# A change to a kernel

A Trainium2 kernel in raw Bass. Each change is traced through the code before it is run; then its result is given, and at the end why.

## The inputs

From the reference program:

~~~python
D_MODEL = 1024
BATCH = 1
SEQ = 256
DEPTH = 2
N_MIXERS = 4
N_PER_MIXER = tuple((DEPTH - m + N_MIXERS - 1) // N_MIXERS for m in range(N_MIXERS))
PLE_DIM = 256
ROPE_THETA = 10000.0
EPS = 1e-6
Q_BLOCK = 128
D_FF = (-((-8 * D_MODEL) // 3) + 255) // 256 * 256
GLA_HEADS = 4
GLA_DK = D_MODEL // 2
GLA_DV = D_MODEL
GLA_HK = GLA_DK // GLA_HEADS
GLA_HV = GLA_DV // GLA_HEADS
GLA_RANK = 16
GLA_TAU = 16.0
GLA_CHUNK = 64
GLA_IN = 2 * GLA_DK + 2 * GLA_DV + 2 * GLA_RANK
DIFF_HEAD_DIM = 64
DIFF_HEADS = D_MODEL // (2 * DIFF_HEAD_DIM)
DIFF_IN = 3 * D_MODEL
SSD_D_INNER = 2 * D_MODEL
SSD_HEAD_DIM = 64
SSD_HEADS = SSD_D_INNER // SSD_HEAD_DIM
SSD_GROUPS = 8
SSD_STATE = 128
SSD_CONV = 5
SSD_CHUNK = 128
SSD_CONV_DIM = SSD_D_INNER + 2 * SSD_GROUPS * SSD_STATE
SSD_IN = SSD_D_INNER + SSD_CONV_DIM + 2 * SSD_HEADS
DIL_PAIRS = ((128, 1), (512, 4), (2048, 16))
DIL_GROUPS = len(DIL_PAIRS)
DIL_HEADS = 16
DIL_HEAD_DIM = 64
DIL_WIDTH = DIL_HEADS * DIL_HEAD_DIM
def setup_inputs(seed=0):
    out = dict(first_inputs(seed))
    for name, value in second_inputs(seed + 1).items():
        if name != "x":
            out[name + "_2"] = value
    return out
def setup_inputs(seed=0):
    import zlib
    import numpy as np
    out = dict(_drawn_inputs(seed))
    spreads = {}
    factors = {'ple_norm': 4.369,
     'gla_b_gate_f': 8.0,
     'gla_b_gate_b': 8.0,
     'diff_lam_q1': 4.683,
     'diff_lam_k1': 6.922,
     'diff_lam_q2': 3.745,
     'diff_lam_k2': 6.36,
     'norm_g_2': 4.069,
     'q_norm_g_2': 8.0,
     'k_norm_g_2': 8.0}
    for name, (base, spread) in spreads.items():
        noise = np.random.default_rng([zlib.crc32(name.encode()), seed]).standard_normal(out[name].shape)
        drawn = base * np.exp(spread * noise) if base else spread * noise
        out[name] = jnp.asarray(drawn.astype(out[name].dtype))
    for name, factor in factors.items():
        out[name] = (out[name] * factor).astype(out[name].dtype)
    return out
~~~

## The kernel

This version passes the check below. Parts that the changes do not touch are left out, as marked.

~~~python
import math
from contextlib import ExitStack
import numpy as np
import concourse.bass as bass
from concourse import mybir
from concourse.alu_op_type import AluOpType as ALU
F32 = mybir.dt.float32
F32R = mybir.dt.float32r
U32 = mybir.dt.uint32
ACT = mybir.ActivationFunctionType
AXX = mybir.AxisListType.X
P = 128
SEQ, D = 256, 1024
TT = SEQ // P
KT = D // P
NW = 512
# ... lines 17 to 21 left out
HALF = D // 2
B = 32
MB_DIRECT = 8
GLA_H, GLA_HK, GLA_HV, GLA_C, GLA_R = 4, 128, 256, 64, 16
GLA_K = GLA_H * GLA_HK
DF_H, DF_HD = 8, 64
LAMBDA_INIT = 0.8 - 0.6 * math.exp(-0.3)
MB_H, MB_HD = 16, 64
CONV_K = 3
IN, OUT = KT // 2, [KT // 4] * 4
LAYER = [IN] * FT + [FKT // 2] * 2 + [IN, 1] * 2
TILES = [1] + [IN] * 6 + OUT + LAYER
GLA_IN, GLA_OUT, FFN_IN0 = 0, 7, 11
FFN_OUT0 = FFN_IN0 + FT
PLE0 = FFN_OUT0 + 2
DF_IN = PLE0 + 4
TILES += [IN] * 6 + OUT + LAYER
DF_OUT = DF_IN + 6
FFN_IN1 = DF_OUT + 4
FFN_OUT1 = FFN_IN1 + FT
PLE1 = FFN_OUT1 + 2
CV_IN = PLE1 + 4
TILES += [IN] * 8 + [IN] * 2
CV_OUT = CV_IN + 8
MB_IN = CV_OUT + 2
TILES += [IN] * 8 + OUT
MB_OUT = MB_IN + 8
END = [0]
for _n in TILES:
    END.append(END[-1] + _n)
UNITS = END[-1]
Z_COLS = 2 * GLA_R * KT
RAW, RING = 4, 8
Z_AT = 4
# ... lines 56 to 61 stand in the diff
def plan(first, tiles, steps, ends_first=False):
    base = END[first]
    found = [(base + u, 1, n, step, arg) for u, row in steps.items() for n, (step, arg) in enumerate(row)]
    found += [(END[first + t + 1], 0 if ends_first else 2, 0, "tile", t) for t in range(tiles)]
    return [(u, step, arg) for u, _, _, step, arg in sorted(found, key=lambda x: x[:3])]
GLA_ORDER = {
    "pe": (
        (4, "zT", 0), (5, "z4", 0), (7, "gates", 0), (11, "cumulate", 0), (11, "cumulate", 1), (14, "scores", 0),
        (17, "scores", 1), (17, "cross", 0), (17, "cross", 1), (18, "out", 0), (18, "out", 1), (22, "out", 2),
        (22, "out", 3), (23, "half", 0), (27, "half", 1),),
    "act": (
        (6, "expabs", 0), (7, "ln", 0), (9, "cumulate", 0), (10, "cumulate", 1), (13, "tile", 3), (17, "cross", 0),
        (17, "cross", 1), (18, "out", 0), (18, "tile", 4), (19, "out", 1), (21, "tile", 5), (23, "out", 2),
        (24, "out", 3), (25, "half", 0), (26, "tile", 6), (27, "half", 1),),
    "dve": (
        (4, "zT", 0), (4, "tile", 1), (5, "z4", 0), (5, "gates", 0), (7, "ln", 0), (9, "tile", 2),
        (10, "cumulate", 0), (11, "cumulate", 1), (13, "far", 0), (15, "scores", 0), (16, "far", 1),
        (16, "scores", 1), (19, "y", 0), (22, "y", 1), (24, "half", 0), (26, "y", 2), (26, "y", 3),
        (27, "half", 1),),
}
DF_ORDER = {
    "pe": (
        (1, "second", 0), (8, "qkT", 0), (11, "qkT", 1), (12, "qkT", 2), (13, "scores", 0), (13, "qkT", 3),
        (13, "scores", 1), (16, "scores", 2), (16, "aT", 0), (17, "qkT", 4), (18, "aT", 1), (18, "scores", 3),
        (19, "qkT", 5), (20, "qkT", 6), (20, "qkT", 7), (20, "scores", 4), (20, "aT", 2), (21, "scores", 5),
        (21, "av", 0), (21, "aT", 3), (21, "av", 1), (21, "scores", 6), (22, "scores", 7), (22, "aT", 4),
        (24, "pair", 0), (24, "av", 2), (24, "av", 3), (25, "aT", 5), (25, "av", 4), (25, "aT", 6), (25, "av", 5),
        (25, "aT", 7), (26, "pair", 1), (26, "av", 6), (26, "av", 7), (27, "pair", 2), (28, "pair", 3),),
    "act": (
        (4, "tile", 0), (8, "tile", 1), (9, "qkT", 0), (12, "qkT", 1), (12, "tile", 2), (12, "qkT", 2),
        (13, "qkT", 3), (14, "scores", 0), (15, "scores", 1), (16, "tile", 3), (16, "aT", 0), (16, "scores", 2),
        (17, "qkT", 4), (17, "aT", 1), (18, "scores", 3), (18, "qkT", 5), (19, "qkT", 6), (19, "qkT", 7),
        (20, "tile", 4), (20, "scores", 4), (20, "aT", 2), (20, "scores", 5), (20, "aT", 3), (21, "av", 1),
        (21, "scores", 6), (21, "aT", 4), (24, "scores", 7), (24, "pair", 0), (24, "tile", 5), (24, "av", 3),
        (24, "aT", 5), (25, "aT", 6), (26, "av", 5), (26, "aT", 7), (26, "pair", 1), (27, "av", 7), (28, "pair", 2),
        (28, "pair", 3),),
    "dve": (
# ... lines 99 to 103 left out
        (22, "soft", 6), (23, "pair", 0), (23, "osums", 1), (23, "soft", 7), (24, "norm", 1), (25, "osums", 2),
        (25, "pair", 1), (26, "norm", 2), (27, "osums", 3), (27, "norm", 3), (27, "pair", 2), (28, "pair", 3),),
# ... lines 106 to 148 left out
T_BANKS = (4, 5, 6, 7)
# ... lines 150 to 155 left out
class Count:
    def __init__(self, sem):
        self.sem, self.value, self.turn, self.rate = sem, {}, None, {}
# ... lines 159 to 161 left out
    def wait(self, eng, name, value):
        if self.turn is not None:
            eng.wait_ge(self.sem(name), self.turn * self.rate[name] + value)
        elif value > 0:
            eng.wait_ge(self.sem(name), value)
    def enter(self, turn, rate):
        self.turn, self.rate, self.before = turn, rate, dict(self.value)
    def leave(self, turns):
# ... lines 170 to 173 left out
        self.turn = None
def build(nc, stream, x, p, cols_d, rows_d, consts_d, wgate_d, out):
    ctx = ExitStack()
    with ctx:
# ... lines 178 to 180 left out
        def sem(name):
            if name not in sems:
                sems[name] = ctx.enter_context(nc.semaphore(name))
            return sems[name]
        bank = [ctx.enter_context(nc.psum_tensor(f"bank{b}", [P, NW], F32)) for b in range(8)]
        raw = sb("raw", [P, RAW, 2 * NW])
        whi = sb("whi", [P, RING, 2 * NW], F32R)
        wlo = sb("wlo", [P, RING, 2 * NW], F32R)
# ... lines 189 to 318 left out
        def _(sp):
# ... lines 320 to 332 left out
            SOURCE = list(range(UNITS))
            for tile in (GLA_OUT, DF_OUT, MB_OUT):
                n = END[tile]
                SOURCE[n + 1], SOURCE[n + 2] = n + 2, n + 1
            for tile in PAIRED:
                for n, (t, k) in enumerate(PAIR_ORDER):
                    SOURCE[END[tile] + n] = END[tile] + (KT // 2) * t + k
            SOURCE[END[CV_OUT] + 3], SOURCE[END[CV_OUT] + 4] = END[CV_OUT] + 4, END[CV_OUT] + 3
            def fetch(lo, hi):
                for n in range(lo, hi):
                    sp.wait_ge(sem("w_lo"), n - RAW + 1)
                    sp.dma_start(raw[:, n % RAW, :], stream[SOURCE[n]]).then_inc(sem(f"raw{n % RAW}"), 16)
            def upto(lo, hi):
                first, last = -(-lo // RAW), hi // RAW
                if last <= first:
                    fetch(lo, hi)
                    return
                fetch(lo, first * RAW)
                with sp.Fori(first, last) as i:
                    for u in range(RAW):
                        sp.wait_ge(sem("w_lo"), i * RAW + (u - RAW + 1))
                        sp.dma_start(raw[:, u, :], stream[i * RAW + u]).then_inc(sem(f"raw{u}"), 16)
                fetch(last * RAW, hi)
            def middle(n, tin):
                for t in range(FT):
# ... lines 358 to 367 left out
                    c.wait(sp, f"ffn_out{par}", c.value[f"ffn_out{par}"])
# ... lines 369 to 419 left out
            for n, (out_tile, tin) in enumerate(((GLA_OUT, FFN_IN0), (DF_OUT, FFN_IN1))):
                upto(done, END[out_tile])
                done = END[out_tile]
                done = second_blocks(2 * n, tin)
                fetch(done, done_at(tin) + 10)
                middle(n, tin)
                done = END[tin + FT] + 14
                done = half_blocks(n, tin + FT)
                done = gate_blocks(n, tin + FT + 2)
            done = second_blocks(4, CV_IN)
            fetch(done, done_at(CV_IN) + 10)
            for t in range(7):
                par, at = t % 2, done_at(CV_IN + t) + 10
                sp.wait_ge(sem("cv_blk"), t + 1)
                sp.dma_start(cv_dram[t], cblk[:, par, :]).then_inc(sem(f"cv_out{par}"), 16)
                fetch(at, at + 1)
                sp.wait_ge(sem(f"cv_out{par}"), 16 * (t // 2 + 1))
                if t >= 2:
                    sp.wait_ge(sem("cv_lhs"), t - 1)
                sp.dma_start(cland[:, par, :, :], cv_dram[t].rearrange("q n -> (q n)")
                             .rearrange("(i p w) -> p i w", i=P // B, p=P)).then_inc(sem(f"cv_land{par}"), 16)
                fetch(at + 1, done_at(CV_IN + t + 1) + 10)
            done = END[CV_IN + 8] + 10
            upto(done, END[MB_IN])
            done = max(done, END[MB_IN])
            done = second_blocks(5, MB_IN)
            for u, step, hd in mb_order("sp"):
                fetch(done, min(u + 10, UNITS))
                done = max(done, min(u + 10, UNITS))
                if step == "out":
                    sp.wait_ge(sem("mb_blk"), hd + 1)
                    sp.dma_start(mb_dram[hd], mblk[:, hd % 2, :]).then_inc(sem(f"mb_out{hd % 2}"), 16)
                elif step == "in":
                    sp.wait_ge(sem(f"mb_out{hd % 2}"), 16 * (hd // 2 + 1))
                    if hd >= 4:
                        sp.wait_ge(sem("mb_av"), hd // 2 - 1)
                    sp.dma_start(mpT[:, hd % 4, :].rearrange("p (i w) -> p i w", i=P // B),
# ... lines 457 to 468 stand in the diff
            def step(ins):
                ins.then_inc(sem("pool_step"), 1)
                c.wait(pool, "pool_step", c.up("pool_step"))
            def power(src, mean, dst, n, scale, eps=EPS):
                step(nc.gpsimd.tensor_scalar(mean, src, scale, eps, ALU.mult, ALU.add))
                return nc.gpsimd.tensor_tensor(dst, mean, neg_half[:, 0:n], ALU.pow)
            def row_norm(j):
                pool.wait_ge(sem("stats"), 4 * (j + 1))
                step(nc.gpsimd.tensor_tensor(ms[:, j, 0, :], stats[:, j, 0, :], stats[:, j, 1, :], ALU.add))
                power(ms[:, j, 0, :], ms[:, j, 1, :], rstd[:, j, :], TT, 1.0 / D).then_inc(sem("rstd"), 1)
            nc.gpsimd.memset(neg_half[:, :], -0.5).then_inc(sem("pool_step"), 1)
            c.wait(pool, "pool_step", c.up("pool_step"))
            row_norm(0)
            for hd in range(GLA_H):
                pool.wait_ge(sem("gla_sq"), TT * (hd + 1))
                both = slice(hd, TT * GLA_H, GLA_H)
                power(oss[:, 0, both], oss[:, 1, both], oss[:, 2, both], TT, 1.0 / GLA_HV)\
                    .then_inc(sem("gla_rstd"), 1)
            for j in (1, 2, 3):
                row_norm(j)
            def head_power(m, k, ss, dst, sig_ss, signal):
                pool.wait_ge(sem(sig_ss), TT * m + k + 1)
                nc.gpsimd.tensor_tensor(dst, ss[:, 0, k * 8:(k + 1) * 8], neg_half[:, 0:8], ALU.pow)\
                    .then_inc(sem(signal), 1)
            def df_onorm(n):
                pool.wait_ge(sem("df_oss"), n + 1)
                nc.gpsimd.tensor_tensor(dss[:, 2, 4 * n:4 * n + 4], dss[:, 1, 4 * n:4 * n + 4], neg_half[:, 0:4], ALU.pow)\
                    .then_inc(sem("df_orstd"), 1)
            for _, what, arg in df_order("pool"):
                if what == "sums":
                    for k in range(TT):
                        at = slice(k * 8, (k + 1) * 8)
                        dst = dqr[:, arg // 3, at] if arg in (0, 3) else dss[:, 2, at]
                        head_power(arg, k, dss, dst, "df_ss", "df_rstd")
# ... lines 503 to 510 left out
        def _(act):
# ... lines 512 to 514 left out
            def split_to(end):
                for u in range(pos[0], min(end, UNITS)):
                    c.wait(act, f"raw{u % RAW}", 16 * (u // RAW + 1))
                    if u >= RING:
                        c.wait(act, "w_used", u - RING + 1)
                    if u == 0:
                        A(wz[:, :, 0, :], raw[:, 0, 0:Z_COLS].rearrange("p (k n) -> p k n", k=KT), ACT.Copy)\
                            .then_inc(sem("w_hi"), 1)
                        continue
                    A(whi[:, u % RING, :], raw[:, u % RAW, :], ACT.Copy).then_inc(sem("w_hi"), 1)
                pos[0] = max(pos[0], min(end, UNITS))
            def lhs_hi(dst, gain, banks, kt0=None):
                kt0 = 2 * (banks[0] - T_BANKS[0]) if kt0 is None else kt0
                for n, b in enumerate(banks):
                    c.wait(act, "lhs_filled", c.up("lhs_filled"))
                    kt = kt0 + 2 * n
# ... lines 531 to 552 left out
            def squares(j, half):
                if j:
                    act.wait_ge(sem("h_new"), 4 * (j - 1) + 2 * (half + 1))
                for t in range(TT):
                    square(j, half, t)
            def square(j, half, t):
                c.wait(act, "stats", c.value.get("stats", 0))
                A(junk[:, :], h[:, t, half * HALF:(half + 1) * HALF], ACT.Square,
# ... lines 561 to 570 left out
            def evacuate(tile, j, dst, width, signal, func=ACT.Copy, scale=None):
                act.wait_ge(sem("rstd"), j + 1)
                c.wait(act, "w_used", done_at(tile))
# ... lines 574 to 587 left out
            A(whi[:, 1, 0:NW], raw[:, 1, 0:NW], ACT.Copy).then_inc(sem("w_hi_first"), 1)
            act.wait_ge(sem("raw1"), 16)
            A(whi[:, 1, NW:], raw[:, 1, NW:], ACT.Copy).then_inc(sem("w_hi"), 1)
# ... lines 591 to 606 left out
            for u, step, arg in gla_order("act"):
# ... lines 608 to 618 left out
                elif step == "cumulate":
                    for g in (2 * arg, 2 * arg + 1):
# ... lines 621 to 624 left out
                        for e, sign in enumerate((1.0, -1.0)):
# ... lines 626 to 630 left out
                elif step == "out":
                    act.wait_ge(sem("gla_head"), arg + 1)
                    for t in range(TT):
                        c.wait(act, "gla_sq", c.value.get("gla_sq", 0))
# ... lines 635 to 639 left out
            def ffn(n, src):
# ... lines 641 to 643 left out
                def tile(t):
                    split_to(done_at(t) + AHEAD)
                    c.wait(act, "w_used", done_at(t))
# ... lines 647 to 654 left out
                with act.Fori(0, turns) as i:
                    c.enter(i, {"w_used": 8, "w_hi": 8, "ffn_silu": 4, **{f"raw{r}": 32 for r in range(RAW)}})
# ... lines 657 to 680 left out
                for half in range(2):
                    t = tple + 2 * half
                    split_to(END[t + 1] + AHEAD - 2 * half)
                    c.wait(act, "w_used", END[t + 1])
# ... lines 685 to 706 left out
            def df_tile(t):
# ... lines 708 to 711 left out
                c.wait(act, "w_used", done_at(DF_IN + t))
# ... lines 713 to 756 left out
            for u, step, arg in df_order("act"):
# ... lines 758 to 768 left out
                elif step == "pair":
                    lhs_hi(X, lambda kt: cols[:, C_DF:C_DF + 1], (DF_Y_BANK[arg],), 2 * arg)
            ffn(1, Y)
            def conv_tile(t):
                split_to(done_at(t) + (3 if t == CV_IN else AHEAD))
                c.wait(act, "w_used", done_at(t))
# ... lines 775 to 783 left out
            with act.Fori(0, 2) as i:
                c.enter(i, {"w_used": 8, "w_hi": 8, "cv_act": 4, **{f"raw{r}": 32 for r in range(RAW)}})
# ... lines 786 to 791 left out
            def mb_tile(t):
                m = MB_QK.index(t) if t in MB_QK else None
                if m is not None:
                    act.wait_ge(sem("rstd"), 8)
                    c.wait(act, "w_used", done_at(MB_IN + t))
# ... lines 797 to 811 left out
            def mb_exp(hd):
# ... lines 813 to 817 left out
                for q in range(TT):
                    lo, hi = (0, P) if q == 0 else (P, 3 * P)
                    A(mp[:, hd % 4, lo:hi], ms2[:, hd % 2, lo:hi], ACT.Exp, bias=mstat[:, hd % 2, 2 + q:3 + q],
# ... lines 821 to 855 left out
            split_to(UNITS)
        @block.vector
        def _(dve):
# ... lines 859 to 861 left out
            def split_to(end):
                for u in range(pos[0], min(end, UNITS)):
                    c.wait(dve, "w_hi", u + 1)
                    if u == 0:
                        V.tensor_tensor(wz[:, :, 1, :], raw[:, 0, 0:Z_COLS].rearrange("p (k n) -> p k n", k=KT),
                                        wz[:, :, 0, :].bitcast(F32), ALU.subtract).then_inc(sem("w_lo"), 1)
                        continue
                    V.tensor_tensor(wlo[:, u % RING, :], raw[:, u % RAW, :],
                                    whi[:, u % RING, :].bitcast(F32), ALU.subtract).then_inc(sem("w_lo"), 1)
                pos[0] = max(pos[0], min(end, UNITS))
            def lhs_lo(dst, gain, banks, kt0=None):
                kt0 = 2 * (banks[0] - T_BANKS[0]) if kt0 is None else kt0
                for n, b in enumerate(banks):
                    c.wait(dve, "lhs_hi", c.up("lhs_hi"))
                    kt = kt0 + 2 * n
                    if gain is None:
                        V.tensor_tensor(dst[1][:, kt:kt + 2, :], bank[b][:, :].rearrange("p (k s) -> p k s", k=2),
                                        dst[0][:, kt:kt + 2, :].bitcast(F32), ALU.subtract)\
                            .then_inc(sem("lhs"), 1)
                        continue
# ... lines 882 to 885 left out
                    last.then_inc(sem("lhs"), 1)
            def norm_gain(j):
                return lambda kt: cols[:, C_NORM + j * KT + kt:C_NORM + j * KT + kt + 1]
            def residual(tile, half, end=None):
                end = END[tile + 1] if end is None else end
                split_to(end + AHEAD - 2)
                c.wait(dve, "w_used", end)
                for t in range(TT):
                    V.tensor_tensor(h[:, t, half * HALF:(half + 1) * HALF], h[:, t, half * HALF:(half + 1) * HALF],
                                    bank[2 * (tile % 2) + t][:, :], ALU.add).then_inc(sem("h_new"), 1)
            def second_blk(news):
                for q in range(2):
                    for t in range(TT):
                        if q == 0:
                            dve.wait_ge(sem("h_new"), news + t + 1)
                        at = slice(HALF + q * 2 * P, HALF + (q + 1) * 2 * P)
# ... lines 902 to 904 left out
            def second_lo(j, dst, r, base):
                split_to(base + 8)
                for q in range(2):
                    for k in range(2):
                        kt = 4 + 2 * q + k
                        dve.wait_ge(sem("g_hi"), 4 * r + 2 * q + k + 1)
                        for t in range(TT):
                            at = slice(t * P, (t + 1) * P)
                            part = sland[:, q, :, :].rearrange("p i (k t b) -> p k t i b", k=2, t=TT)[:, k, t]
                            last = V.scalar_tensor_tensor(dst[1][:, kt, at].rearrange("p (i b) -> p i b", b=B), part,
# ... lines 915 to 932 left out
            for part in (0, 32):
                for d in range(2):
                    V.tensor_copy(spread[part:part + 32, d * 64:(d + 1) * 64].rearrange("p (t n) -> p t n", t=TT)[:, :, 0:GLA_R],
                                  ident[part:part + 32, part + d * GLA_R:part + (d + 1) * GLA_R].unsqueeze(1)
# ... lines 937 to 998 left out
            for u, step, arg in gla_order("dve"):
# ... lines 1000 to 1012 left out
                elif step == "tile":
                    dve.wait_ge(sem("gla_zT"), 1)
                    dve.wait_ge(sem("w_used"), done_at(GLA_IN + arg))
# ... lines 1016 to 1051 left out
            def ffn(n, src):
                tin, tout, tple = layer(n)
                j = 3 * n + 1
                def product(t):
                    split_to(done_at(t) + AHEAD)
                    for k in range(TT):
                        c.wait(dve, "ffn_silu", c.up("ffn_silu"))
# ... lines 1059 to 1065 left out
                def blocks(t):
                    par = (t - tin) % 2
                    c.wait(dve, f"ffn_out{par}", c.value.get(f"ffn_out{par}", 0))
                    c.wait(dve, "ffn_mid", c.value["ffn_mid"])
# ... lines 1070 to 1079 left out
                def parts(t, kt, at):
# ... lines 1081 to 1085 left out
                    c.wait(dve, f"ffn_land{par}", c.up(f"ffn_land{par}", 16))
                    V.tensor_scalar(rows_of(0), src_ap, 1.0, None, ALU.mult).then_inc(sem("ffn_hi"), 1)
                    c.wait(dve, "ffn_hi", c.up("ffn_hi"))
# ... lines 1089 to 1097 left out
                with dve.Fori(0, turns) as i:
                    c.enter(i, {"w_hi": 8, "w_lo": 8, "ffn_silu": 4, "ffn_mid": 4, "ffn_hi": 2, "ffn_lhs": 2,
# ... lines 1100 to 1117 left out
                for t in range(TT):
                    dve.wait_ge(sem("h_new"), 12 * n + 4 + t + 1)
                    V.transpose(hblk[:, :].rearrange("p (f k t b) -> p t f k b", f=P // B, t=TT, b=B)[:, t],
                                h[:, t, 0:HALF].rearrange("p (k b f) -> p f k b", b=B, f=P // B)).then_inc(sem("h_blk"), 1)
# ... lines 1122 to 1135 left out
                for half in range(2):
# ... lines 1137 to 1139 left out
                    c.wait(dve, "w_used", END[t + 2])
# ... lines 1141 to 1143 left out
                    for k in range(TT):
                        dve.wait_ge(sem("ple_gated"), TT * (2 * n + half) + k + 1)
                        V.tensor_tensor(h[:, k, half * HALF:(half + 1) * HALF], h[:, k, half * HALF:(half + 1) * HALF],
                                        gated[:, k, :], ALU.add).then_inc(sem("h_new"), 1)
                        if half == 0:
                            dve.wait_ge(sem("h_new"), 12 * n + 8 + k + 1)
                            V.transpose(gblk[:, k, :].rearrange("p (f k b) -> p f k b", f=P // B, b=B),
                                        h[:, k, 0:HALF].rearrange("p (k b f) -> p f k b", b=B, f=P // B))\
# ... lines 1152 to 1176 left out
            for w in range(2):
                for m in range(2):
                    g = rows[:, (R_GQ, R_GK)[w] + m * DF_HD:(R_GQ, R_GK)[w] + (m + 1) * DF_HD]
                    lo, hi = m * DF_HD, (m + 1) * DF_HD
                    by = (1.0, DF_HD ** 0.5)[w]
                    V.scalar_tensor_tensor(rot[:, w, 0, :, lo:hi], cos, by, g.unsqueeze(1).to_broadcast([P, TT, DF_HD]),
                                           ALU.mult, ALU.mult)
                    V.scalar_tensor_tensor(rot[:, w, 1, :, lo:lo + HD2], sin[:, :, 0:HD2], by,
                                           g[:, HD2:DF_HD].unsqueeze(1).to_broadcast([P, TT, HD2]), ALU.mult, ALU.mult)
                    V.scalar_tensor_tensor(rot[:, w, 1, :, lo + HD2:hi], sin[:, :, HD2:DF_HD], by,
# ... lines 1187 to 1193 left out
            V.tensor_reduce(lam[:, 0:2], do[:, 0, 0:2 * DF_HD].rearrange("p (a e) -> p a e", a=2), AXX, ALU.add)\
                .then_inc(sem("df_lam"), 1)
            def head_sums(t, sq, ss, sig_sq, sig_ss, sig_rstd):
                for k in range(TT):
# ... lines 1198 to 1200 left out
                    V.tensor_reduce(ss[:, 0, k * 8:(k + 1) * 8], sq[:, k, :, :], AXX, ALU.add).then_inc(sem(sig_ss), 1)
# ... lines 1202 to 1207 left out
            def df_rope(t, k):
                w = (0, 1, 1, 0)[t]
                for k in (k,):
# ... lines 1211 to 1226 left out
                    V.tensor_tensor(xt, xt, dm2[:, k, :], ALU.add).then_inc(sem("df_rope"), 1)
# ... lines 1228 to 1245 left out
            def df_soft(hd):
# ... lines 1247 to 1253 left out
                for q in range(TT):
                    V.scalar_tensor_tensor(DF_P[hd][:, 0, q, :], DF_P[hd][:, 1, q, :], stt[:, q:q + 1],
                                           DF_P[hd][:, 0, q, :], ALU.mult, ALU.add).then_inc(sem("df_a"), 1)
            def df_osums(n):
                dve.wait_ge(sem("df_osq"), n + 1)
                V.tensor_reduce(dss[:, 1, 4 * n:4 * n + 4].rearrange("p (q a) -> p q a", q=TT),
                                osq[:, :, 2 * (n % 2):2 * (n % 2) + 2, :], AXX, ALU.add).then_inc(sem("df_oss"), 1)
# ... lines 1261 to 1270 left out
            for u, step, arg in df_order("dve"):
# ... lines 1272 to 1287 left out
                elif step == "pair":
# ... lines 1289 to 1292 left out
            def conv_product(t):
                split_to(done_at(t) + (3 if t == CV_IN else AHEAD))
                for k in range(TT):
                    c.wait(dve, "cv_act", c.up("cv_act"))
# ... lines 1297 to 1302 left out
            def conv_blocks(t):
                par = (t - CV_IN) % 2
                c.wait(dve, f"cv_out{par}", c.value.get(f"cv_out{par}", 0))
                c.wait(dve, "cv_prod", c.value["cv_prod"])
# ... lines 1307 to 1309 left out
            def conv_parts(t, blk, at, last=False):
                par = (t - CV_IN) % 2
                split_to(at + AHEAD)
                if last:
                    dve.wait_ge(sem("cv_T_filled"), 1)
                    part = [bank[T_BANKS[par]][:, m * SEQ:(m + 1) * SEQ].rearrange("p (t i b) -> p t i b", t=TT, b=B)
                            for m in range(2)]
                else:
                    c.wait(dve, f"cv_land{par}", c.up(f"cv_land{par}", 16))
                    part = [cland[:, par, :, :].rearrange("p i (m t b) -> p m t i b", m=2, t=TT)[:, m] for m in range(2)]
                def tap(k):
                    return cols[:, bass.ds(blk * CONV_K + (C_CONV + k), 1)]
                def step(ins):
                    ins.then_inc(sem("cv_step"), 1)
                    c.wait(dve, "cv_step", c.up("cv_step"))
                step(V.tensor_copy(cu[:, par, CONV_K - 1:].rearrange("p (t i b) -> p t i b", t=TT, b=B), part[0]))
                step(V.tensor_scalar(cc[:, 0, :], cu[:, par, 0:SEQ], tap(0), None, ALU.mult))
                step(V.scalar_tensor_tensor(cc[:, 1, :], cu[:, par, 1:SEQ + 1], tap(1), cc[:, 0, :],
                                            ALU.mult, ALU.add))
                step(V.scalar_tensor_tensor(cc[:, 2, :], cu[:, par, 2:SEQ + 2], tap(2), cc[:, 1, :],
                                            ALU.mult, ALU.add))
                step(V.tensor_tensor(*(cc[:, n, :].rearrange("p (t i b) -> p t i b", t=TT, b=B) for n in (3, 2)), part[1],
# ... lines 1332 to 1342 left out
            with dve.Fori(0, 2) as i:
                c.enter(i, {"w_hi": 8, "w_lo": 8, "cv_act": 4, "cv_prod": 4, "cv_step": 12, "cv_lhs": 2,
# ... lines 1345 to 1364 left out
            def mb_max(hd):
# ... lines 1366 to 1369 left out
                V.scalar_tensor_tensor(ms2[:, hd % 2, 0:3 * P], consts[:, K_DIST:K_DIST + 3 * P], slope,
                                       bank[4 + hd % 2][:, 0:3 * P], ALU.mult, ALU.add)\
# ... lines 1372 to 1391 left out
                V.tensor_tensor(z4, z4, mrec[:, :, 4 * g:4 * g + 4].unsqueeze(3).to_broadcast([P, TT, 4, MB_HD]),
                                ALU.mult).then_inc(sem("mb_zn"), 1)
            def mb_y(g):
                dve.wait_ge(sem("mb_zT_filled"), g + 1)
                if g < MB_GROUPS - 1:
                    dve.wait_ge(sem("mb_oT"), g + 1)
                else:
                    dve.wait_ge(sem("mb_av"), MB_PAIRS)
                    dve.wait_ge(sem("mb_zT"), 1)
                for k in range(2):
                    at = slice(k * SEQ, (k + 1) * SEQ)
                    oT, zT_ = (moT[:, 2 * g + k, :], bank[4 + g % 2][:, at]) if g < MB_GROUPS - 1 \
                        else (bank[7][:, at], mzT[:, at])
                    V.tensor_tensor(moT[:, 2 * g + k, :], oT, zT_, ALU.mult).then_inc(sem("mb_y"), 1)
            def mb_ylo(g):
                for k in (2 * g, 2 * g + 1):
                    dve.wait_ge(sem("mb_yhi"), k + 1)
                    V.tensor_tensor(Y[1][:, k, :], moT[:, k, :], Y[0][:, k, :].bitcast(F32), ALU.subtract)\
                        .then_inc(sem("mb_lhs"), 1)
            for u, step, arg in mb_order("dve"):
                split_to(u + AHEAD)
                if step == "sums":
                    head_sums(arg, msq65, mss, "mb_sq", "mb_ss", "mb_rstd")
                elif step == "unit":
                    dve.wait_ge(sem("mb_in"), TT * (MB_QK[arg] + 1))
                    head_unit(arg, arg, mtok, mss, "mb_rstd", "mb_unit", 1 + arg % 2)
                elif step == "max":
                    mb_max(arg)
                elif step == "blk":
                    mb_blocks(arg)
                elif step == "zn":
                    mb_zn(arg)
                elif step == "y":
                    mb_y(arg)
                elif step == "ylo":
# ... lines 1427 to 1436 stand in the diff
            T = nc.tensor
            free = {}
            def claim(b):
                if b in free:
                    c.wait(pe, *free[b])
            UPPER = {"lhs": ("lhs_hi", 1), "mb_lhs": ("mb_yhi", 1), "cv_lhs": ("cv_step", 6), "ffn_lhs": ("ffn_hi", 1)}
            def product(tile, lhs, signal, kt0=0, need=None, hooks=(), beside=None, part=None,
                        only=None, at=None, turned=False, inside=None):
                pair = 2 * (tile % 2)
                hooks = dict(hooks)
                n = TILES[tile]
                for k in range(n) if only is None else (only,):
                    u = END[tile] + k if at is None else at
                    if beside is not None:
                        beside(u)
                    if k in hooks:
                        hooks[k]()
                    if k == 0 and part != 1:
                        claim(pair)
                        claim(pair + 1)
                    fresh = None if need is None else need[kt0 // 2 + k]
                    upper = None if fresh is None else fresh[2] if len(fresh) == 3 else \
                        (UPPER[fresh[0]][0], UPPER[fresh[0]][1] * fresh[1]) if fresh[0] in UPPER else None
                    if u == 1:
                        pe.wait_ge(sem("x_first"), 1)
                        pe.wait_ge(sem("w_hi_first"), 1)
                    elif upper is not None:
                        c.wait(pe, *upper)
                    elif fresh is not None:
                        c.wait(pe, *fresh)
                    if u != 1:
                        c.wait(pe, "w_hi", u + 1)
                    terms = ((0, whi), (0, wlo), (1, whi))
# ... lines 1470 to 1481 stand in the diff
                        kt = kt0 + 2 * k + kk
                        last = T.matmul(bank[pair + t][:, :],
# ... lines 1484 to 1497 stand in the diff
                        inside(u)
                    if i == 2 and upper is not None:
                        c.wait(pe, *fresh[:2])
                    if i == 1:
                        c.wait(pe, "w_lo", u + 1)
                    for kk in range(2):
                        if u == 1 and i == 0 and kk == 1:
                            c.wait(pe, *upper)
                            c.wait(pe, "w_hi", 2)
                        for hd in range(GLA_H):
                            last = T.matmul(bank[pair + hd // 2][:, hd % 2 * SEQ:(hd % 2 + 1) * SEQ],
                                            w[:, u % RING, kk * NW + hd * P:kk * NW + (hd + 1) * P], lhs[a][:, kt + kk, :],
                                            start=k == kk == i == hd % 2 == 0, stop=k == n - 1 and kk == 1 and i == 1,
                                            skip_group_check=True)
                last.then_inc(sem("w_used"), 1)
            def lhs_T(src, banks, kt0=None):
                need = []
                kt0 = 2 * (banks[0] - T_BANKS[0]) if kt0 is None else kt0
                for n, b in enumerate(banks):
                    claim(b)
                    for k in range(2):
                        for t in range(TT):
                            kt = kt0 + 2 * n + k
                            last = T.transpose(bank[b][:, k * SEQ + t * P:k * SEQ + (t + 1) * P],
                                               src[:, t, kt * P:(kt + 1) * P], ident)
                    last.then_inc(sem("lhs_filled"), 1)
                    free[b] = ("lhs", c.up("lhs"))
                    need.append(free[b])
                return need
            def second_need(r):
                return [("g_lhs", 2 * r + q + 1, ("g_hi", 4 * r + 2 * q + 2)) for q in range(2)]
            def first_tiles(tile, lhs, signal, need, beside=None):
                for n, (t, k) in enumerate(PAIR_ORDER):
                    product(tile + t, lhs, signal if k == 3 else None, need=need if t == 0 else None,
                            beside=beside, only=k, at=END[tile] + n)
            def h_T(half, version):
                pe.wait_ge(sem("h_new"), 4 * (version - 1) + 2 * (half + 1))
                return lhs_T(h, (4, 5) if half == 0 else (6, 7))
            def parts(tile, lhs, need, beside, version=None):
                got = []
                for n, (t, k) in enumerate(((0, 0), (1, 0), (0, 1), (1, 1))):
                    product(tile + t, lhs, None, part=0, need=need if t == 0 else None, beside=beside,
                            only=k, at=END[tile] + n)
                for t in range(2):
                    hooks = [(1, lambda: got.extend(h_T(0, version)))] if version and t == 1 else ()
                    product(tile + 2 + t, lhs, "h_new", kt0=4, part=1, need=need if t == 0 else None, beside=beside,
                            hooks=hooks)
                return got
            def chained(tile, lhs, signal, version, need=None, hooks=()):
                got = []
                product(tile, lhs, signal, need=need, hooks=hooks)
                product(tile + 1, lhs, signal, hooks=[(2, lambda: got.extend(h_T(0, version)))])
                return got
            pe.wait_ge(sem("warm"), 1)
            for n in range(WARM):
                last = T.matmul(bank[1][:, 0:SEQ], warm[:, 0:P], warm[:, :], start=True, stop=True)
            last.then_inc(sem("w_used"), 1)
# ... lines 1555 to 1559 left out
            for n in range(KEEP):
                T.matmul(bank[1][:, 0:SEQ], warm[:, 0:P], warm[:, :], start=True, stop=True)
            need += [("lhs", n + 1) for n in range(1, KT // 2)]
            def z_product():
                claim(6)
                pe.wait_ge(sem("w_lo"), 1)
                pe.wait_ge(sem("lhs"), KT // 2)
                for kt in range(KT):
                    for a in range(2):
                        last = T.matmul(bank[6][0:4 * GLA_R, 0:SEQ], wz[:, kt, :, :].rearrange("p i n -> p (i n)"),
# ... lines 1570 to 1572 left out
            def z_factors():
                pe.wait_ge(sem("gla_diag"), 3)
                claim(4)
                for t in range(TT):
                    last = T.matmul(bank[4][:, t * P:(t + 1) * P], gtmp[:, 2, 0:P],
# ... lines 1578 to 1580 left out
            def z_spread():
# ... lines 1582 to 1584 left out
                claim(5)
                T.matmul(bank[5][:, 0:SEQ], spread[:, :], zT[:, :], start=True, stop=True)\
                    .then_inc(sem("gla_z4_filled"), 1)
                free[5] = ("gla_z4", 1)
            def pre_gates():
                pe.wait_ge(sem("gla_z4"), 1)
                pe.wait_ge(sem("wg_in"), 8 * 16)
                for g in range(4):
                    claim(T_BANKS[g])
                for g in range(4):
                    r = slice(32 * g, 32 * g + GLA_R + 1)
                    T.matmul(bank[T_BANKS[g]][:, :], zR[r, (g % 2) * P:(g % 2 + 1) * P], wg[r, :], start=True, stop=True)\
                        .then_inc(sem("gla_pre"), 1)
                    free[T_BANKS[g]] = ("gla_abs", g + 1)
            def cumulate(d):
                pe.wait_ge(sem("gla_la"), 4)
                pe.wait_ge(sem("consts_in"), 16)
                for g in (2 * d, 2 * d + 1):
                    claim(T_BANKS[g])
                    for k in range(2):
                        for t in range(TT):
                            hd = 2 * (g % 2) + k
                            last = T.matmul(bank[T_BANKS[g]][:, k * SEQ + t * P:k * SEQ + (t + 1) * P],
# ... lines 1608 to 1611 left out
            def gla_cross(d):
# ... lines 1613 to 1615 left out
                claim(b)
                for hd in range(GLA_H):
                    last = T.matmul(bank[b][:, hd * P:(hd + 1) * P], kD[:, d, hd * SEQ + GLA_C:hd * SEQ + 3 * GLA_C],
# ... lines 1619 to 1621 left out
            def gla_scores(t):
                pe.wait_ge(sem("gla_gated"), 6)
                for d in range(2):
                    claim(S_BANK[t][d])
                    for hd in range(GLA_H):
                        for half in range(2):
                            at = slice(hd * SEQ + t * P + half * GLA_C, hd * SEQ + t * P + (half + 1) * GLA_C)
                            to = hd * P + half * GLA_C
                            T.matmul(bank[S_BANK[t][d]][half * GLA_C:(half + 1) * GLA_C, to:to + GLA_C],
                                     kE[:, d, at], qE[:, d, at], start=True, stop=True, skip_group_check=True)
                pe.wait_ge(sem("gla_kD"), 6)
                for hd in range(GLA_H):
                    for d in range(2):
                        key, query = d * GLA_C, (1 - d) * GLA_C
                        k0 = hd * SEQ + GLA_EDGE[t] * GLA_C
                        q0 = hd * SEQ + t * P + query
                        last = T.matmul(bank[S_BANK[t][d]][key:key + GLA_C, hd * P + query:hd * P + query + GLA_C],
                                        kD[:, d, k0:k0 + GLA_C], qE[:, d, q0:q0 + GLA_C],
                                        start=True, stop=True, skip_group_check=True)
# ... lines 1641 to 1643 left out
            def gla_o(hd):
# ... lines 1645 to 1648 left out
                claim(b)
                for t in range(TT):
                    at = slice(t * GLA_HV, (t + 1) * GLA_HV)
                    T.matmul(bank[b][:, at], probs[:, t, hd * P:(hd + 1) * P],
# ... lines 1653 to 1655 left out
                    last = T.matmul(bank[b][:, at], cross[:, 1 - t, hd * P:(hd + 1) * P],
# ... lines 1657 to 1660 left out
            def gla_beside(u):
                if u == Z_AT:
                    z_product()
                for at, step, arg in gla_order("pe"):
                    if at != u:
                        continue
# ... lines 1667 to 1689 left out
            def ffn(n, src, got):
# ... lines 1691 to 1695 left out
                with pe.Fori(0, turns) as i:
                    c.enter(i, {"w_hi": 8, "w_lo": 8, "w_used": 8, "ffn_mid": 4})
# ... lines 1698 to 1706 left out
                product(tout, M, "h_new", need=need)
                product(tout + 1, M, "h_new")
# ... lines 1709 to 1718 left out
                c.up("h_new", 4)
                return half1
            half = ffn(0, X, got)
            def df_T(n):
# ... lines 1723 to 1727 left out
                claim(at)
                for k in range(2):
                    for tt in range(TT):
                        last = T.transpose(bank[at][:, k * SEQ + tt * P:k * SEQ + (tt + 1) * P],
# ... lines 1732 to 1734 left out
            def df_scores(hd):
                if hd % 2 == 0:
                    pe.wait_ge(sem("df_T"), (3, 4, 7, 8)[hd // 2])
                for b in DF_S_BANKS[hd]:
                    claim(b)
                for q in range(TT):
                    for m in range(2):
                        r = slice(m * DF_HD, (m + 1) * DF_HD)
                        last = T.matmul(bank[DF_S_BANKS[hd][m]][:, q * SEQ:(q + 1) * SEQ], dT[r, 0, hd, q * P:(q + 1) * P],
# ... lines 1744 to 1747 left out
            def df_aT(hd):
                pe.wait_ge(sem("df_a"), TT * (hd + 1))
                claim(6)
                for k in range(TT):
                    for q in range(TT):
                        last = T.transpose(bank[6][:, k * SEQ + q * P:k * SEQ + (q + 1) * P],
# ... lines 1754 to 1756 left out
            def df_av(hd):
# ... lines 1758 to 1761 left out
                if hd % 2 == 0:
                    claim(b)
                    free[b] = ("df_o", hd // 2 + 1)
                for q in range(TT):
                    for k in range(TT):
                        last = T.matmul(bank[b][:, q * SEQ + (hd % 2) * P:q * SEQ + (hd % 2 + 1) * P],
# ... lines 1768 to 1771 left out
            def df_beside(u):
                for at, step, arg in df_order("pe"):
                    if at != u:
                        continue
# ... lines 1776 to 1785 left out
                    elif step == "pair":
# ... lines 1787 to 1792 left out
            def cv_T(t):
                b = T_BANKS[(t - CV_IN) % 2]
                c.wait(pe, "cv_prod", TT * (t - CV_IN + 1))
                claim(b)
                for m in range(2):
                    for tt in range(TT):
                        last = T.transpose(bank[b][:, m * SEQ + tt * P:m * SEQ + (tt + 1) * P],
# ... lines 1800 to 1804 left out
            with pe.Fori(0, 2) as i:
                c.enter(i, {"w_hi": 8, "w_lo": 8, "w_used": 8, "cv_prod": 4})
# ... lines 1807 to 1818 left out
            product(CV_OUT, Y, "h_new", need=cv_need, only=3, at=out_at + 4)
            product(CV_OUT + 1, Y, None, only=1, at=out_at + 5)
            product(CV_OUT + 1, Y, None, only=2, at=out_at + 6, hooks=[(2, lambda: got.extend(h_T(0, 7)))])
            product(CV_OUT + 1, Y, "h_new", only=3, at=out_at + 7)
            def mb_T(m):
                pe.wait_ge(sem("mb_unit"), TT * (m + 1))
                for b in range(2):
                    claim(4 + b)
                    for k in range(2):
                        for tt in range(TT):
                            last = T.transpose(bank[4 + b][:, k * SEQ + tt * P:k * SEQ + (tt + 1) * P],
# ... lines 1830 to 1832 left out
            def mb_scores(i):
                if i % 4 == 0:
                    pe.wait_ge(sem("mb_T"), 4 * (i // 4 + 1))
                for m in range(2):
                    claim(4 + m)
                for q in range(TT):
                    for m in range(2):
                        r = slice(m * MB_HD, (m + 1) * MB_HD)
                        last = T.matmul(bank[4 + m][:, (0, P)[q]:(P, 3 * P)[q]], mT[r, 0, i, q * P:(q + 1) * P],
# ... lines 1842 to 1845 left out
            def mb_pT(hd):
                pe.wait_ge(sem("mb_exp"), TT * (hd + 1))
                claim(6)
                for n in range(3):
                    last = T.transpose(bank[6][:, n * P:(n + 1) * P], mp[:, hd % 4, n * P:(n + 1) * P], ident)
                last.then_inc(sem("mb_pT_filled"), 1)
                free[6] = ("mb_pT", hd + 1 - MB_DIRECT)
            def mb_av(i):
# ... lines 1854 to 1859 left out
                if i % 2 == 0:
                    claim(7)
                    free[7] = ("mb_oT", i // 2 + 1)
                c0 = i % 2 * SEQ
                for k in range(TT):
                    for m in range(2):
                        hd = 2 * i + m
                        last = T.matmul(bank[7][m * MB_HD:(m + 1) * MB_HD, c0 + k * P:c0 + SEQ],
# ... lines 1868 to 1870 left out
                                        start=k == 0, stop=True, skip_group_check=True)
                last.then_inc(sem("mb_av"), 1)
            def mb_zT(g):
                b = 4 + g % 2
                pe.wait_ge(sem("mb_zn"), g + 1)
                claim(b)
                for k in range(2):
                    for t in range(TT):
                        kt = 2 * g + k
                        last = T.transpose(bank[b][:, k * SEQ + t * P:k * SEQ + (t + 1) * P],
# ... lines 1881 to 1884 left out
            def mb_beside(u):
                for at, step, arg in mb_order("pe"):
                    if at != u:
                        continue
# ... lines 1889 to 1901 left out
            parts(MB_OUT, Y, halves, mb_beside)
# ... lines 1903 to 1910 left out
def _parts(w):
    return np.concatenate([_units(w[k:k + HALF], _plain(D)) for k in (0, HALF)])
# ... lines 1913 to 1922 left out
    half = DF_HD // 2
# ... lines 1924 to 1932 left out
def kernel(**inputs):
# ... lines 1934 to 1951 left out
    cols = np.concatenate(
        [g.reshape(-1, P).T for g in norms + [a["gla_g_out"][0], a["diff_g_sub"][0]]]
# ... lines 1954 to 1970 left out
~~~

## The check

Each version is built for the chip and then run in the instruction-level simulator with its race detector on. The run must end, and the outputs must be finite and agree with the reference within bounds. A version can fail by a data race, a semaphore race, a deadlock, NaN or inf, wrong values, a read of memory that it has not written, or a refusal by the build. The simulator fills memory that was never written with NaN and refuses most reads of bytes that still belong to an earlier tile.

## Change 1, to the kernel above

~~~diff
--- before.py
+++ after.py
@@ -56,6 +56,7 @@
 WARM, KEEP = 4, 2
 AHEAD = 6
 PAIRED = (FFN_IN0, FFN_IN1, CV_IN, MB_IN)
+LAST = ((0, 0, NW), (1, 0, NW // 2), (1, NW // 2, NW))
 PAIR_ORDER = ((0, 0), (0, 1), (1, 0), (1, 1), (0, 2), (0, 3), (1, 2), (1, 3))
 def done_at(tile):
     return END[tile + 1] + (2 if tile in PAIRED else 0)
@@ -457,12 +458,14 @@
                                  mb_dram[hd].rearrange("q n -> (q n)").rearrange("(i p w) -> p i w", i=P // B, p=P))\
                         .then_inc(sem(f"mb_land{hd // 2 % 2}"), 16)
             fetch(done, UNITS)
-            for half in range(2):
-                for t in range(TT):
-                    sp.wait_ge(sem("h_new"), 28 + 2 * half + t + 1)
-                    sp.dma_start(out[t * P:(t + 1) * P, half * HALF:(half + 1) * HALF],
-                                 h[:, t, half * HALF:(half + 1) * HALF]).then_inc(sem("out_done"), 16)
-            sp.wait_ge(sem("out_done"), 64)
+            for t in range(TT):
+                sp.wait_ge(sem("h_new"), 28 + t + 1)
+                sp.dma_start(out[t * P:(t + 1) * P, 0:HALF], h[:, t, 0:HALF]).then_inc(sem("out_done"), 16)
+            for n, (t, lo, hi) in enumerate(LAST):
+                sp.wait_ge(sem("h_new"), 30 + n + 1)
+                sp.dma_start(out[t * P:(t + 1) * P, HALF + lo:HALF + hi], h[:, t, HALF + lo:HALF + hi])\
+                    .then_inc(sem("out_done"), 16)
+            sp.wait_ge(sem("out_done"), 16 * (TT + len(LAST)))
         @block.gpsimd
         def _(pool):
             c = Count(sem)
@@ -1427,10 +1430,15 @@
                     mb_ylo(arg)
             split_to(UNITS)
             residual(MB_OUT + 2, 0)
-            for t in range(TT):
-                dve.wait_ge(sem("last"), t + 1)
-                V.tensor_tensor(h[:, t, HALF:], h[:, t, HALF:], bank[2 * ((MB_OUT + 3) % 2) + t][:, :], ALU.add)\
-                    .then_inc(sem("h_new"), 1)
+            pair = 2 * ((MB_OUT + 3) % 2)
+            dve.wait_ge(sem("w_used"), UNITS - 1)
+            V.tensor_tensor(h[:, 1, HALF:], h[:, 1, HALF:], bank[pair + 1][:, :], ALU.add).then_inc(sem("h_part"), 1)
+            dve.wait_ge(sem("h_part"), 1)
+            for n, (t, lo, hi) in enumerate(LAST):
+                b = pair if t == 0 else (pair + 2) % 4 + n - 1
+                dve.wait_ge(sem("last"), n + 1)
+                V.tensor_tensor(h[:, t, HALF + lo:HALF + hi], h[:, t, HALF + lo:HALF + hi], bank[b][:, 0:hi - lo],
+                                ALU.add).then_inc(sem("h_new"), 1)
         @block.tensor
         def _(pe):
             c = Count(sem)
@@ -1470,12 +1478,14 @@
                     if turned:
                         turned_unit(u, pair, k, kt0 + 2 * k, lhs, upper, fresh, n, inside)
                         continue
+                    if u == UNITS - 1:
+                        last_unit(u, pair, k, kt0 + 2 * k, lhs, n)
+                        continue
                     order = [(t, kk, i) for t in range(TT) for kk in range(2) for i in range(3)]
-                    if u != UNITS - 1:
-                        order.sort(key=lambda x: x[2])
+                    order.sort(key=lambda x: x[2])
                     for turn, (t, kk, i) in enumerate(order):
                         a, w = terms[i]
-                        if turn == (1 if u == UNITS - 1 else 4):
+                        if turn == 4:
                             c.wait(pe, "w_lo", u + 1)
                         if turn == 8 and upper is not None:
                             c.wait(pe, *fresh[:2])
@@ -1484,14 +1494,23 @@
                                         lhs[a][:, kt, t * P:(t + 1) * P],
                                         w[:, u % RING, kk * NW:(kk + 1) * NW],
                                         start=part != 1 and k == kk == i == 0,
-                                        stop=part != 0 and k == n - 1 and kk == 1 and i == 2)
-                        if u == UNITS - 1 and kk == 1 and i == 2:
-                            last.then_inc(sem("last"), 1)
-                    if u != UNITS - 1:
-                        last.then_inc(sem("w_used"), 1)
+                                        stop=part != 0 and kk == 1 and i == 2 and (k == n - 1 or (u == UNITS - 2 and t == 1)))
+                    last.then_inc(sem("w_used"), 1)
                 if signal is not None:
                     for t in range(TT):
                         free[pair + t] = (signal, c.up(signal))
+            def last_unit(u, pair, k, kt, lhs, n):
+                c.wait(pe, "w_lo", u + 1)
+                for m, (t, lo, hi) in enumerate(LAST):
+                    b = pair if t == 0 else (pair + 2) % 4 + m - 1
+                    if t:
+                        claim(b)
+                    for kk in range(2):
+                        for i, a, w in ((0, 0, whi), (1, 0, wlo), (2, 1, whi)):
+                            last = T.matmul(bank[b][:, 0:hi - lo], lhs[a][:, kt + kk, t * P:(t + 1) * P],
+                                            w[:, u % RING, kk * NW + lo:kk * NW + hi],
+                                            start=t == 1 and kk == i == 0, stop=kk == 1 and i == 2)
+                    last.then_inc(sem("last"), 1)
             def turned_unit(u, pair, k, kt, lhs, upper, fresh, n, inside):
                 for i, a, w in ((0, 0, whi), (2, 1, whi), (1, 0, wlo)):
                     if i == 2 and inside is not None:
~~~

### Trace

1. The hunks in order.
- Hunk 1 adds `LAST`: pieces (t, lo, hi) = (0, 0, 512), (1, 0, 256), (1, 256, 512).
- Hunk 2 (SP): five output DMAs instead of four; waits `h_new` 29 to 33; final `out_done` 80.
- Hunk 3 (DVE): one add of `bank[pair + 1]` behind `w_used`, new semaphore `h_part`, three adds behind `last`.
- Hunk 4 (PE): unit `UNITS - 1` goes to `last_unit`; the sort and `turn == 4` become unconditional.
- Hunk 5 (PE): new `stop` clause, unconditional `w_used` increment, and `last_unit`, which writes three banks and increments `last`.

2. Tile numbers. `TILES` opens with 1 + 6 + 4 = 11 entries, so `FFN_IN0` = 11. FT is left out; D_FF = 2816 suggests 11. Summing: `DF_IN` = 11 + FT + 6, `FFN_IN1` = `DF_IN` + 10, `CV_IN` = `FFN_IN1` + FT + 6 = 33 + 2·FT, `MB_IN` = `CV_IN` + 10, `MB_OUT` = 51 + 2·FT. `MB_OUT` is odd for any FT. `MB_OUT + 3` is even, so `pair` = 0: banks 0 and 1. `MB_OUT + 2` and `MB_OUT` use banks 2 and 3. `(pair + 2) % 4 + m - 1` gives bank 2 for m = 1 and bank 3 for m = 2, on PE and DVE alike.

3. The units of `parts(MB_OUT, ...)`, with U = `UNITS`. Units U-8 to U-5 are part 0 on tiles `MB_OUT` (banks 2, 3) and `MB_OUT + 1` (banks 0, 1), with `start` at k = 0. Units U-4 and U-3 are `MB_OUT + 2`, part 1, banks 2, 3. Units U-2 and U-1 are `MB_OUT + 3`, banks 0, 1, with `kt0=4`, so `last_unit` gets kt = 6 and reads kt 6 and 7.

4. Arithmetic. Bank 0 (t = 0) takes m = 0 with `start=t == 1 and ...` false, so it adds onto the sum begun at U-7. Is its written-bit state intact? No `start` matmul falls on bank 0 in between in the printed lines. Bank 1 holds kt 0 to 5 after U-2, where the new clause `u == UNITS - 2 and t == 1` closes it. For bank 0 at U-2, k = 0 and n - 1 = 1, so it stays open. Banks 2 and 3 start fresh and hold the kt 6, 7 terms for weight columns `kk * NW + lo : kk * NW + hi`, 0:256 and 256:512, placed at bank columns 0:256. DVE adds `bank[b][:, 0:hi - lo]` into `HALF + lo:HALF + hi`. The t = 1 total is bank 1 plus the two pieces, and all three terms (hi·whi, hi·wlo, lo·whi) remain.

5. The meaning of `w_used >= UNITS - 1`. The warm-up line `last.then_inc(sem("w_used"), 1)` stands for unit 0, and ACT's `c.wait(act, "w_used", u - RING + 1)` fits one increment per unit: unit u leaves u + 1. Unit U-2 leaves U-1, which is the final value, since `last_unit` does not increment it, as the old last unit did not. The increment rides on the last matmul of U-2. The Trainium skill, "PSUM — Partial Sum Buffer", states that matmuls start and complete in program order, so bank 1 is complete when DVE reads it. `residual(MB_OUT + 2, 0)` waits for `END[tile + 1]` = U-2, still reachable.

6. Bank conflicts. While DVE reads bank 1, PE runs m = 0 on bank 0; nothing in `last_unit` names bank 1. DVE reads bank 0 after `last >= 1`, while PE writes banks 2 and 3. It reads bank 2 after `last >= 2` while PE writes bank 3, and bank 3 after `last >= 3`. Each pairing is on different banks.

7. Can PE overwrite banks 2 and 3 before `residual(MB_OUT + 2, 0)` has read them? `product(tile + 2 + t, lhs, "h_new", ...)` for t = 0 ends with `free[pair + t] = (signal, c.up(signal))`, and `claim(b)` waits on those entries. The protection holds only if PE's private count equals the real `h_new` value. Real values from SP's lines: the residual adds make 29 (bank 2) and 30 (bank 3). PE's count: each layer has an out projection (`parts`, 4), two FFN out products (4) and `c.up("h_new", 4)`, giving 12, in line with DVE's `12 * n + 4 + t + 1`. Two layers give 24. The conv tail shows two signalled products, `CV_OUT` and `CV_OUT + 1` with `only=3`, giving 28. `MB_OUT + 2` then records 29 and 30. Parts of the PE program are left out, so the sum covers the printed calls; it agrees with SP's 28.

8. Does `mb_beside` touch `free[2]`, `free[3]` or those banks at U-1? The printed MB helpers use banks 4 to 7 only. `free[pair + t]` for `MB_OUT + 3` is `free[0]` and `free[1]`, so the claims see ("h_new", 29) and ("h_new", 30).

9. Deadlock? PE at m = 1 needs `h_new` 29. DVE reaches the residual after its `mb_order` loop and `split_to(UNITS)`. `w_lo` for U-1 needs ACT's `w_hi`, which needs `w_used >= U - 8`, long met. The loop's `ylo` steps feed `mb_lhs`, which `halves` gates at U-4 and U-3 (its definition is left out). A DVE step needing PE work after U-1 is the remaining question: `beside(u)` for U-1 runs before `last_unit`, and the matmuls of U-3 already consume the last Y blocks, which come from `ylo`, the end of the MB chain. The residual itself needs only `w_used >= U-2`. No cycle forms.

10. Operand waits in `last_unit`. `c.wait(pe, "w_hi", u + 1)` runs before the branch, `w_lo` is waited on entry, and `need` is None for this tile because kt 6, 7 were waited for at U-3.

11. DVE neighbours. The `h_part` add reads and writes `h[:, 1, HALF:]`; the n = 1, 2 adds read it again. The Trainium skill, "VectorE: DVE Perf Modes", warns that same-engine read-after-write needs a semaphore; `dve.wait_ge(sem("h_part"), 1)` supplies it. The earlier writer of that region is the conv residual (`h_new` up to 28). Is it ordered? The MB input products depend on the norm of that h, and `w_used >= U-1` follows them. The residual adds just before touch columns 0:HALF only. The three last adds are disjoint. Each has one PSUM input, fp32, the other in SBUF from partition 0.

12. SP. `h_new` now runs 29, 30 (residual), 31 (t = 0), 32, 33, all incremented by DVE instructions in queue order; the `h_part` add does not increment it. Waits: 29, 30, then 30 + n + 1 = 31, 32, 33. The DMA at 29 reads `h[:, 0, 0:HALF]`, never written again. The pieces of `out` cover rows 0:256 and columns 0:1024 once each. `out_done` is waited only at the full 16·5 = 80, so partial counts cannot satisfy it.

13. Resources. `h_part` adds one semaphore; the skill gives 256 per core, and the total in use cannot be formed from the printed lines. No SBUF is added. The new matmuls of the two t = 1 pieces have 256 moving columns, within one bank.

14. Weighing. No fault follows from the printed lines. The riskiest new access is the `start` matmul into banks 2 and 3 against the residual's reads, closed by `claim(b)` on `h_new` 29 and 30. Lesser risks are the accumulation-group check on the early `stop` for bank 1, which does close that group, and the semaphore count. The version is expected to pass.

Verdict before the run: it passes the check (chance of passing: 88 in 100).

### Result

The version passed the check. It also gave the right result on a Trainium2 chip.

## Why change 1 passed

A near version failed with a data race:

~~~text
PsumBankConflict: PSUM bank conflict (core 0): DVE READ(bank1) and the earlier PE WRITE(bank1) both use PSUM bank 1, partitions 0-31, and nothing orders them: the earlier instruction is PE instruction #4135 and engine DVE is only synchronized with PE instructions through #4129.
Prior Instruction I-9358 :  PE Matmult out=[dt.float32@bank1_set+256:[[512, 128], [1, 256]]] in=[dt.float32r@whi_set+768:[[8192, 128], [1, 256]], dt.float32r@y_lo_set+1920:[[2048, 128], [1, 128]]] start_tensor_calc=False stop_tensor_calc=True tile_size=(128, 128) tile_position=(0, 0)  update:S[last]++1
[cut]
~~~

From that version to this one (the hunks that bear on the fault; one other is left out):

~~~diff
--- before.py
+++ after.py
@@ -1431,8 +1431,13 @@
             split_to(UNITS)
             residual(MB_OUT + 2, 0)
+            pair = 2 * ((MB_OUT + 3) % 2)
+            dve.wait_ge(sem("w_used"), UNITS - 1)
+            V.tensor_tensor(h[:, 1, HALF:], h[:, 1, HALF:], bank[pair + 1][:, :], ALU.add).then_inc(sem("h_part"), 1)
+            dve.wait_ge(sem("h_part"), 1)
             for n, (t, lo, hi) in enumerate(LAST):
+                b = pair if t == 0 else (pair + 2) % 4 + n - 1
                 dve.wait_ge(sem("last"), n + 1)
-                V.tensor_tensor(h[:, t, HALF + lo:HALF + hi], h[:, t, HALF + lo:HALF + hi],
-                                bank[2 * ((MB_OUT + 3) % 2) + t][:, lo:hi], ALU.add).then_inc(sem("h_new"), 1)
+                V.tensor_tensor(h[:, t, HALF + lo:HALF + hi], h[:, t, HALF + lo:HALF + hi], bank[b][:, 0:hi - lo],
+                                ALU.add).then_inc(sem("h_new"), 1)
         @block.tensor
         def _(pe):
@@ -1497,10 +1502,13 @@
             def last_unit(u, pair, k, kt, lhs, n):
                 c.wait(pe, "w_lo", u + 1)
-                for t, lo, hi in LAST:
+                for m, (t, lo, hi) in enumerate(LAST):
+                    b = pair if t == 0 else (pair + 2) % 4 + m - 1
+                    if t:
+                        claim(b)
                     for kk in range(2):
-                        for a, w in ((0, whi), (0, wlo), (1, whi)):
-                            last = T.matmul(bank[pair + t][:, lo:hi], lhs[a][:, kt + kk, t * P:(t + 1) * P],
+                        for i, a, w in ((0, 0, whi), (1, 0, wlo), (2, 1, whi)):
+                            last = T.matmul(bank[b][:, 0:hi - lo], lhs[a][:, kt + kk, t * P:(t + 1) * P],
                                             w[:, u % RING, kk * NW + lo:kk * NW + hi],
-                                            start=False, stop=True, skip_group_check=True)
+                                            start=t == 1 and kk == i == 0, stop=kk == 1 and i == 2)
                     last.then_inc(sem("last"), 1)
             def turned_unit(u, pair, k, kt, lhs, upper, fresh, n, inside):
~~~

The risk is the tail, where DVE adds one piece of `LAST` while PE still writes the next. The rule comes from the Trainium skill, "PSUM — Partial Sum Buffer", and the message agrees: two engines on one bank × quadrant collide even at disjoint columns.

The near version wrote both t = 1 pieces to `bank[pair + t][:, lo:hi]`, bank 1. I-9358 is the last matmul of piece (1, 256, 512): `bank1_set+256`, `whi_set+768` = 512 + 256, `y_lo_set+1920` = 7·256 + 128. DVE is synchronized through #4129, six matmuls (one piece: 2 × 3) before #4135, which matches `last >= 2`. The printed part of the message does not show the reader, but the near version's DVE loop fixes it: n = 0 reads bank 0 and n = 2 waits for `last >= 3`, so the read of bank 1 behind `last >= 2` is the n = 1 add of columns 0:256.

The line that keeps this version right is `b = pair if t == 0 else (pair + 2) % 4 + m - 1`, mirrored on DVE: the pieces go to banks 0, 2 and 3, each read after its own `last` count. Bank 1 is finished one unit earlier and read behind `w_used >= UNITS - 1`; `h_part` orders that add before the later adds to the same columns. `claim(b)` holds the `start` matmuls on banks 2 and 3 until the residual has read them (`h_new` 29, 30).

The trace in hindsight. Step 6 decided it: each DVE read was paired with the concurrent PE write and the banks differed, which is what the near version lacked. The message confirms step 2's `pair` = 0 (t = 1 is bank 1) and step 3's kt 7. Step 14 named the reuse of banks 2 and 3 as riskiest; the near run points at step 6's question instead. Steps 7, 9 and 11 rested on left-out lines (PE's `h_new` count, `halves`, the conv residual), and step 2 inferred FT, which its parity result did not need. The pass settles the doubts on the early `stop`, the semaphore total and the `claim(b)` values.

To carry over. When a matmul output is split into column pieces so that evacuation overlaps the remaining matmuls, check that each piece being read lies in a different PSUM bank (or quadrant) from the piece being written, since disjoint columns do not suffice. Check also that a borrowed bank waits for its previous reader.
